# A change to a kernel

A Trainium2 kernel in Tile. Each change is traced through the code before it is run; then its result is given, and at the end why.

## The inputs

From the reference program:

~~~python
D_MODEL = 1024
BATCH = 1
SEQ = 512
DEPTH = 2
HEAD_DIM = 64
GRID_W = 64
BLOCK = 128
NA_HEADS = 8
NA_ROW_K = 8
NA_COL_K = 16
SW_Q_HEADS = 8
SW_KV_HEADS = 2
SW_WINDOW = 128
DIFF_HEADS = 4
N_BRANCH = 3
BRANCH_W = 512
D_FF = 2816
ROPE_THETA = 10000.0
EPS = 1e-6
NEG = -1e30
A_W = NA_HEADS * HEAD_DIM
B_QW = SW_Q_HEADS * HEAD_DIM
B_KVW = SW_KV_HEADS * HEAD_DIM
C_QKW = 2 * DIFF_HEADS * HEAD_DIM
C_VW = DIFF_HEADS * 2 * HEAD_DIM
SPLIT_SIZES = (A_W, A_W, A_W, B_QW, B_KVW, B_KVW, C_QKW, C_QKW, C_VW, N_BRANCH * D_MODEL)
IN_COLS = sum(SPLIT_SIZES)
kernel_name = "hybrid_natten_swa_diffattn_macaron_encoder"
_drawn_inputs = setup_inputs
def setup_inputs(seed: int = 0) -> dict:
    key = jax.random.key(seed)
    ks = jax.random.split(key, 24)
    L, D, F = DEPTH, D_MODEL, D_FF
    def nrm(k, shape, scale):
        return jax.random.normal(k, shape, jnp.float32) * scale
    def gain(k, n):
        return 1.0 + nrm(k, (L, n), 0.05)
    return {
        "x": nrm(ks[0], (BATCH, SEQ, D), 1.0),
        "ffn1_pre_g": gain(ks[1], D),
        "ffn1_w_gu": nrm(ks[2], (L, D, 2 * F), D ** -0.5),
        "ffn1_w_down": nrm(ks[3], (L, F, D), F ** -0.5),
        "ffn1_post_g": gain(ks[4], D),
        "mix_pre_g": gain(ks[5], D),
        "w_in": nrm(ks[6], (L, D, IN_COLS), D ** -0.5),
        "na_rpb": nrm(ks[7], (L, NA_HEADS, 2 * NA_ROW_K - 1, 2 * NA_COL_K - 1), 0.5),
        "sw_sink": nrm(ks[8], (L, SW_Q_HEADS), 1.0),
        "diff_lambda_q1": nrm(ks[9], (L, HEAD_DIM), 0.1),
        "diff_lambda_k1": nrm(ks[10], (L, HEAD_DIM), 0.1),
        "diff_lambda_q2": nrm(ks[11], (L, HEAD_DIM), 0.1),
        "diff_lambda_k2": nrm(ks[12], (L, HEAD_DIM), 0.1),
        "diff_subln_g": gain(ks[13], 2 * HEAD_DIM),
        "w_branch": nrm(ks[14], (L, N_BRANCH, BRANCH_W, D), BRANCH_W ** -0.5),
        "b_gate": nrm(ks[15], (L, N_BRANCH, D), 0.1),
        "w_out": nrm(ks[16], (L, D, D), D ** -0.5),
        "mix_post_g": gain(ks[17], D),
        "ffn2_pre_g": gain(ks[18], D),
        "ffn2_w_gu": nrm(ks[19], (L, D, 2 * F), D ** -0.5),
        "ffn2_w_down": nrm(ks[20], (L, F, D), F ** -0.5),
        "ffn2_post_g": gain(ks[21], D),
    }
def setup_inputs(seed=0):
    import zlib
    import numpy as np
    out = dict(_drawn_inputs(seed))
    spreads = {}
    factors = {'sw_sink': 8.0, 'diff_lambda_q1': 2.938, 'ffn2_post_g': 2.669}
    for name, (base, spread) in spreads.items():
        noise = np.random.default_rng([zlib.crc32(name.encode()), seed]).standard_normal(out[name].shape)
        drawn = base * np.exp(spread * noise) if base else spread * noise
        out[name] = __import__('jax').numpy.asarray(drawn.astype(out[name].dtype))
    for name, factor in factors.items():
        out[name] = (out[name] * factor).astype(out[name].dtype)
    return out
~~~

## The kernel

This version passes the check below.

~~~python
import math
from contextlib import ExitStack
import numpy as np
import concourse.bass as bass
import concourse.tile as tile
from concourse import mybir
from concourse._compat import with_exitstack
F32 = mybir.dt.float32
F32R = mybir.dt.float32r
AF = mybir.ActivationFunctionType
ALU = mybir.AluOpType
AX = mybir.AxisListType
P = 128
L = 2
D = 1024
KD = D // P
T = 512
NT = T // P
FF = 2816
KF = FF // P
HALVES = (slice(0, T // 2), slice(T // 2, T))
WHOLE = slice(0, T)
EPS = 1e-6
NEG = -1e30
WB = 8
TAIL_FF, TAIL_MIX = 1, 2
AHEAD = 3
PAD_FF = -(TAIL_FF * KF) % 4
NBLOCKS = L * (
    2 * (2 * KF * KD + KF * KD + TAIL_FF * KF + PAD_FF) + 54 * KD + 3 * 4 * KD + KD * KD + TAIL_MIX * KD
)
NTILES = NBLOCKS // WB
QA, KA, VA, QB, KB, VB, QC, KC, VC, GL = 0, 4, 8, 12, 16, 17, 18, 22, 26, 30
COLS = {}
NCOLS = 0
for _l in range(L):
    for _n, _w in (
        ("ffn1_pre_g", 8),
        ("ffn1_post_g", 8),
        ("mix_pre_g", 8),
        ("mix_post_g", 8),
        ("ffn2_pre_g", 8),
        ("ffn2_post_g", 8),
        ("b_gate", 24),
        ("diff_subln_g", 1),
    ):
        COLS[_n, _l] = NCOLS
        NCOLS += _w
ROWN = ("diff_lambda_q1", "diff_lambda_k1", "diff_lambda_q2", "diff_lambda_k2", "sw_sink")
ROWW = 4 * 64 + 8
RPBW = 64
CONSTW = 384 + 128
TABLEW = 512 + 512 + 512 + 384
ORDER = """
qa0 qa1 aa0 qa2 aa1 qa3 ga0 aa2 kb ga1 ga2 ga3 aa3 qb0 ga4 ga5 ga6 ga7 ab0
qb1 ya0 ya1 ya2 ya3 ab1 qb2 ya4 ya5 ya6 ya7 ab2 qb3 qc0 ab3 qc1 gb0 ac0
gb1 yb0 yb1 qc2 gb2 yb2 ac1 gb3 yb3 gb4 yb4 qc3 gb5 yb5 ac2 gb6 yb6 gb7 yb7 ac3
gc0 gc1 fc yc0 yc1 gc2 yc2 gc3 yc3 gc4 yc4 gc5 yc5 gc6 yc6 gc7 yc7
"""
def window(i):
    return max(0, i - 1), min(NT, i + 2)
def shape_constants():
    t = np.zeros((P, TABLEW), np.float32)
    d = np.arange(P) % 64
    inv = np.float32(10000.0) ** (-np.arange(0, 64, 2, dtype=np.float32) / np.float32(64))
    ang = np.arange(T, dtype=np.float32)[None, :] * inv[d % 32][:, None]
    t[:, 0:512] = np.cos(ang)
    t[:, 512:1024] = np.sin(ang) * np.where(d < 32, -1.0, 1.0)[:, None]
    at = 1024
    ci = np.arange(P) % 16
    for i, deltas in ((0, (0, 1)), (3, (-1, 0)), (1, (-1, 0, 1))):
        q = 16 * i + ci
        start = np.clip(q - 8, 0, 48)
        for dl in deltas:
            k = 16 * (i + dl) + ci
            ok = (k[None, :] >= start[:, None]) & (k[None, :] < start[:, None] + 16)
            t[:, at : at + P] = np.where(ok, 0.0, NEG)
            at += P
    c = np.zeros((P, CONSTW), np.float32)
    at = 0
    q = np.arange(P)[:, None]
    for dl in (-1, 0, 1):
        k = P * dl + np.arange(P)[None, :]
        c[:, at : at + P] = np.where(np.abs(q - k) <= 128, 0.0, NEG)
        at += P
    c[:, at : at + P] = np.eye(P)
    return t, c
@with_exitstack
def encoder_kernel(ctx: ExitStack, tc: tile.TileContext, order, xT, wts, cols, rows, rpb, consts, tables, out):
    nc = tc.nc
    PSUM = bass.MemoryType.PSUM
    cp = ctx.enter_context(tc.tile_pool(name="cp", bufs=1))
    sb = ctx.enter_context(tc.tile_pool(name="sb", bufs=1))
    ps = ctx.enter_context(tc.tile_pool(name="ps", bufs=1, space=PSUM))
    dr = ctx.enter_context(tc.tile_pool(name="dr", bufs=1, space=bass.MemoryType.DRAM))
    phase = [None]
    BUFS = {"h": 8, "x": 24, "t": 6, "r": 2, "wr": 3, "wh": 4, "wl": 4}
    ABUFS = {"f": {"a": 2 * KF}, "m": {"rr": 3, "tx": 5, "st": 16, "g": 10, "s": 2, "pt": 4}}
    PBUFS = {"mm": 3, "at": 4, "o": 1}
    def open_phase(kind):
        pool = ExitStack()
        phase[0] = (kind, pool.enter_context(tc.tile_pool(name=nm("ph"), bufs=1, reuse_waits="tile")))
        return pool
    serial = [0]
    def nm(s):
        serial[0] += 1
        return f"{s}{serial[0]}"
    def big(tag, dt=F32, shape=(P, T), name="v"):
        if tag in BUFS:
            return sb.tile(list(shape), dt, tag=tag, name=nm(name), bufs=BUFS[tag])
        kind, pool = phase[0]
        return pool.tile(list(shape), dt, tag=tag, name=nm(name), bufs=ABUFS[kind][tag])
    def small(tag, w=4, bufs=4):
        return sb.tile([P, w], F32, tag=tag, name=nm(tag), bufs=bufs)
    def bank(tag):
        return ps.tile([P, T], F32, tag=tag, name=nm(tag), bufs=PBUFS[tag])
    V, A, G, PE = nc.vector, nc.scalar, nc.gpsimd, nc.tensor
    def f(t):
        return t.bitcast(F32)
    cons = cp.tile([P, CONSTW], F32, tag="cons", name="cons")
    colt = cp.tile([P, NCOLS], F32, tag="colt", name="colt")
    rowt = cp.tile([P, L, ROWW], F32, tag="rowt", name="rowt")
    ones = cp.tile([P, P], F32, tag="ones", name="ones")
    half = cp.tile([P, NCOLS], F32, tag="half", name="half")
    nlam = cp.tile([P, L], F32, tag="nlam", name="nlam")
    nsink = cp.tile([P, L, 8], F32, tag="nsink", name="nsink")
    gsub = cp.tile([P, L], F32, tag="gsub", name="gsub")
    dummy = cp.tile([P, 1], F32, tag="dummy", name="dummy")
    maskB = cons[:, 0:384]
    ident = cons[:, 384:512]
    h = [big("h", name="h") for _ in range(KD)]
    nc.scalar.dma_start(colt, cols)
    nc.scalar.dma_start(cons, consts)
    for hs in HALVES:
        for b in range(KD):
            nc.sync.dma_start(h[b][:, hs], xT[b * P : (b + 1) * P, hs])
    G.memset(ones, 1.0)
    V.tensor_scalar(out=half, in0=colt, scalar1=0.5, scalar2=None, op0=ALU.mult)
    def col(name, l, b=0, t=None):
        c = COLS[name, l] + b
        return (colt if t is None else t)[:, c : c + 1]
    HB = WB // 2
    stream = {"raw": None, "ready": [], "made": 0, "ahead": AHEAD}
    def ensure(n):
        while stream["made"] < min(n, NTILES * 2):
            i = stream["made"]
            if i % 2 == 0:
                raw = sb.tile([P, WB, P], F32, tag="wr", name=nm("wr"), bufs=BUFS["wr"])
                nc.sync.dma_start(raw.rearrange("p a b -> p (a b)"), wts[i // 2])
                stream["raw"] = raw
            raw = stream["raw"][:, i % 2 * HB : i % 2 * HB + HB, :]
            hi, lo = (sb.tile([P, HB, P], F32R, tag=t, name=nm(t), bufs=BUFS[t]) for t in ("wh", "wl"))
            A.activation(hi, raw, AF.Copy)
            V.tensor_tensor(out=lo, in0=raw, in1=f(hi), op=ALU.subtract)
            stream["ready"].append((hi, lo))
            stream["made"] += 1
    def wblk(name, l, r, c):
        n = len(order)
        if n % HB == 0:
            ensure(n // HB + 1 + stream["ahead"])
            stream["tile"] = stream["ready"].pop(0)
        order.append((name, l, r, c))
        hi, lo = stream["tile"]
        return hi[:, n % HB, :], lo[:, n % HB, :]
    def mm3(acc, w, x, start, stop):
        PE.matmul(acc, w[0], x[0], start=start, stop=False)
        PE.matmul(acc, w[0], x[1], start=False, stop=False)
        PE.matmul(acc, w[1], x[0], start=False, stop=stop)
    def dense(blocks, X, tags=("mm",), cs=WHOLE, accs=None, ws=None):
        accs = accs or [bank(tags[i % len(tags)]) for i in range(len(blocks))]
        n = len(X)
        kept = []
        for k in range(n):
            x = X[k][0][:, cs], X[k][1][:, cs]
            for i, (acc, (name, l, r0, c)) in enumerate(zip(accs, blocks)):
                w = ws[k * len(blocks) + i] if ws else wblk(name, l, r0 + k, c)
                kept.append(w)
                mm3(acc[:, cs], w, x, k == 0, k == n - 1)
        return (accs, kept) if cs == HALVES[0] else accs
    def dense1(name, l, c, X, r0=0, tag="mm"):
        return dense([(name, l, r0, c)], X, (tag,))[0]
    def split(src, tag="a", scale=None, shape=(P, T)):
        hi = big(tag, F32R, shape, name="hi")
        lo = big(tag, F32R, shape, name="lo")
        if scale is None:
            A.activation(hi, src, AF.Copy)
            V.tensor_tensor(out=lo, in0=src, in1=f(hi), op=ALU.subtract)
        else:
            A.activation(hi, src, AF.Copy, scale=scale)
            V.scalar_tensor_tensor(out=lo, in0=src, scalar=scale, in1=f(hi), op0=ALU.mult, op1=ALU.subtract)
        return hi, lo
    def inv_rms(parts, n, nt, extra=None):
        tot = bank("o")
        for t in range(nt):
            c = slice(t * P, (t + 1) * P)
            for i, sq in enumerate(parts):
                PE.matmul(tot[:, t : t + 1], sq[:, c], ones[:, 0:1], start=i == 0, stop=i == len(parts) - 1)
        ms, r = small("ms"), small("rs")
        if extra is None:
            V.tensor_scalar(out=ms[:, :nt], in0=tot[:, :nt], scalar1=1.0 / n, scalar2=EPS, op0=ALU.mult, op1=ALU.add)
        else:
            V.scalar_tensor_tensor(
                out=ms[:, :nt], in0=tot[:, :nt], scalar=1.0 / n, in1=extra, op0=ALU.mult, op1=ALU.add
            )
        A.activation(r[:, :nt], ms[:, :nt], AF.Sqrt)
        V.reciprocal(out=r[:, :nt], in_=r[:, :nt])
        dg = big("t", name="dg")
        for t in range(nt):
            V.tensor_scalar(
                out=dg[:, t * P : (t + 1) * P], in0=ident, scalar1=r[:, t : t + 1], scalar2=None, op0=ALU.mult
            )
        rep = bank("at")
        PE.matmul(rep[:, : nt * P], ones, dg[:, : nt * P], start=True, stop=True)
        return rep[:, : nt * P], ms
    class Squares:
        def __init__(self, eng):
            self.eng = eng
            self.acc, self.last, self.seen = None, [None, None], []
        def add(self, src, cs=WHOLE, last=False):
            if not last and cs not in self.seen and WHOLE not in self.seen:
                if self.acc is None:
                    self.acc = big("t", name="ss")
                self.seen.append(cs)
                A.activation(self.acc[:, cs], src, AF.Square)
                return
            sq = big("t", name="sq")
            A.activation(sq[:, cs], src, AF.Square)
            if last:
                for i, hs in enumerate(HALVES):
                    if cs == WHOLE or cs == hs:
                        self.last[i] = sq
            else:
                self.eng.tensor_tensor(out=self.acc[:, cs], in0=self.acc[:, cs], in1=sq[:, cs], op=ALU.add)
    def begin(update, gcol, first, X):
        s = Squares(V)
        accs = ws = None
        for i, hs in enumerate(HALVES):
            for b in range(KD):
                update(i, b)
                hi, lo = X[b]
                A.activation(hi[:, hs], h[b][:, hs], AF.Copy, scale=gcol(b))
                V.scalar_tensor_tensor(
                    out=lo[:, hs], in0=h[b][:, hs], scalar=gcol(b), in1=f(hi)[:, hs], op0=ALU.mult, op1=ALU.subtract
                )
            if i == 0:
                update(1, None)
                accs, ws = dense(first, X, ("mm", "at"), hs)
            else:
                dense(first, X, (), hs, accs, ws)
        for hs in HALVES:
            for b in range(KD):
                s.add(h[b][:, hs], hs, last=b == KD - 1)
        return accs, s
    def finish_rms(s, want_e2):
        rB = big("r", name="rB")
        e2 = small("e2", NT, 2) if want_e2 else None
        for i, hs in enumerate(HALVES):
            rep, ms = inv_rms([s.acc[:, hs], s.last[i][:, hs]], D, 2)
            V.tensor_copy(rB[:, hs], rep)
            if want_e2:
                V.tensor_scalar(out=e2[:, 2 * i : 2 * i + 2], in0=ms[:, :2], scalar1=EPS, scalar2=None, op0=ALU.mult)
        return rB, e2
    def fresh():
        return [(big("x", F32R, name="hi"), big("x", F32R, name="lo")) for _ in range(KD)]
    def end(name, l, X, group, tail, gcol, e2):
        y = [big("x", name="y") for _ in range(KD)]
        s = Squares(G)
        def take(b, acc, cs):
            V.tensor_scalar(out=y[b][:, cs], in0=acc[:, cs], scalar1=gcol(b), scalar2=None, op0=ALU.mult)
            s.add(acc[:, cs], cs, last=b == KD - 1)
        for m in range(0, KD - tail, group):
            n = min(group, KD - tail - m)
            for b, acc in enumerate(dense([(name, l, 0, m + i) for i in range(n)], X, ("mm", "at"))):
                take(m + b, acc, WHOLE)
        def scales(i):
            hs = HALVES[i]
            extra = e2[:, 2 * i : 2 * i + 2] if e2 is not None else None
            return inv_rms([s.acc[:, hs], s.last[i][:, hs]], D, 2, extra)[0]
        def part(i):
            for m in range(KD - tail, KD):
                acc = dense([(name, l, 0, m)], X, ("mm",) if m % 2 else ("at",), HALVES[i])
                acc = acc[0][0] if i == 0 else acc[0]
                take(m, acc, HALVES[i])
        A.activation(dummy, y[KD - tail - 1][:, 0:1], AF.Sqrt, scale=0.0)
        part(0)
        reps = [scales(0)]
        part(1)
        def update(i, b):
            hs = HALVES[i]
            if b is None:
                reps.append(scales(1))
                return
            V.tensor_tensor(out=y[b][:, hs], in0=y[b][:, hs], in1=reps[i], op=ALU.mult)
            G.tensor_tensor(out=h[b][:, hs], in0=h[b][:, hs], in1=y[b][:, hs], op=ALU.add)
        return update
    def align():
        while len(order) % HB:
            order.append(order[-1])
    def ffn(l, which, update):
        gu, dn = f"ffn{which}_w_gu", f"ffn{which}_w_down"
        X = fresh()
        firsts = [(gu, l, 0, 0), (gu, l, 0, KF)]
        (g0, u0), s = begin(update, lambda b: col(f"ffn{which}_pre_g", l, b), firsts, X)
        rB, e2 = finish_rms(s, True)
        act = []
        def finish(pg, pu):
            t = big("t", name="t")
            V.tensor_tensor(out=t, in0=pg, in1=rB, op=ALU.mult)
            A.activation(t, t, AF.Silu)
            V.tensor_tensor(out=t, in0=t, in1=pu, op=ALU.mult)
            act.append(split(t, "a"))
        finish(g0, u0)
        for m in range(1, KF):
            finish(dense1(gu, l, m, X), dense1(gu, l, KF + m, X, tag="at"))
        update = end(dn, l, act, 2, TAIL_FF, lambda b: col(f"ffn{which}_post_g", l, b, half), e2)
        align()
        return update
    def perm(ap):
        return ap.rearrange("p (r j c) -> p j r c", r=8, j=4)
    def natural(ap):
        return ap.rearrange("p (j r c) -> p j r c", r=8, j=4)
    def stacks(x, both):
        hi, lo = split(x, "tx")
        res = []
        for s in range(2):
            own = slice(64 * s, 64 * s + 64)
            st = big("st", F32R, name="st")
            nc.sync.dma_start(f(st)[0:64], f(hi)[own])
            nc.sync.dma_start(f(st)[64:128], f(lo)[own])
            sw = None
            if both:
                sw = big("st", F32R, name="sw")
                nc.sync.dma_start(f(sw)[0:64], f(lo)[own])
                nc.sync.dma_start(f(sw)[64:128], f(hi)[own])
            res.append((st, sw))
        return res
    def turn(x, heads):
        tp = bank("at")
        for b in range(NT):
            PE.transpose(tp[:, b * P : (b + 1) * P], x[:, b * P : (b + 1) * P], ident)
        if heads == 2:
            v = [big("st", F32R, (P, 2, 2, P), name="v") for _ in range(2)]
            for g in range(2):
                src = tp[:, g * 256 : g * 256 + 256].rearrange("p (b h d) -> p b h d", b=2, h=2)
                vv = v[g].rearrange("p b h (e d) -> p b h e d", e=2)
                A.activation(vv[:, :, :, 0, :], src, AF.Copy)
                V.tensor_tensor(out=vv[:, :, :, 1, :], in0=src, in1=f(v[g]).rearrange("p b h (e d) -> p b h e d", e=2)[:, :, :, 0, :], op=ALU.subtract)
            return lambda j, s: v[j // 2][:, j % 2, s, :]
        return split(tp, "st")
    def softmax_pv(sq, sk, vof, bias, scale, sink, odst, oview):
        ss, nmx = [], small("nmx")
        sall, at = big("s", shape=(P, NT * T), name="s"), 0
        for i in range(NT):
            j0, j1 = window(i)
            n = (j1 - j0) * P
            sp = bank("at")[:, :n]
            qs = sq[0][:, i * P : (i + 1) * P]
            PE.matmul(sp, qs, sk[0][:, j0 * P : j1 * P], start=True, stop=False)
            PE.matmul(sp, qs, sk[1][:, j0 * P : j1 * P], start=False, stop=True)
            s = sall[:, at : at + n]
            at += n
            V.tensor_tensor_reduce(
                out=s, in0=sp, in1=bias(i), scale=-1.0, scalar=3e38, op0=ALU.add, op1=ALU.min,
                accum_out=nmx[:, i : i + 1],
            )
            ss.append(s)
        if sink is not None:
            V.tensor_scalar(out=nmx, in0=nmx, scalar1=scale, scalar2=sink[1], op0=ALU.mult, op1=ALU.min)
        l = small("l")
        for i in range(NT):
            A.activation(ss[i], ss[i], AF.Exp, scale=-scale, bias=nmx[:, i : i + 1], accum_out=l[:, i : i + 1])
        if sink is not None:
            es = small("es")
            A.activation(es, nmx, AF.Exp, bias=sink[0])
            V.tensor_tensor(out=l, in0=l, in1=es, op=ALU.add)
        V.reciprocal(out=l, in_=l)
        for i in range(NT):
            V.tensor_scalar(out=ss[i], in0=ss[i], scalar1=l[:, i : i + 1], scalar2=None, op0=ALU.mult)
        op = bank("o")
        for j in range(NT):
            i0, i1 = window(j)
            n = (i1 - i0) * P
            tp = bank("at")[:, :n]
            for i in range(i0, i1):
                c = (j - window(i)[0]) * P
                PE.transpose(tp[:, (i - i0) * P : (i - i0 + 1) * P], ss[i][:, c : c + P], ident)
            hi, lo = split(tp, "pt", shape=(P, n))
            o = op[:, i0 * P : i1 * P]
            PE.matmul(o, vof(j), hi, start=j == 0, stop=False, skip_group_check=True)
            PE.matmul(o, vof(j), lo, start=False, stop=j == NT - 1, skip_group_check=True)
        t = big("t", shape=(64, T), name="ot")
        A.activation(t, op[64:128, :], AF.Copy)
        V.tensor_tensor(out=odst, in0=oview(op[0:64, :]), in1=oview(t), op=ALU.add)
    def rope(acc, cosR, sinR):
        raw = big("tx", name="raw")
        A.activation(raw, acc, AF.Copy)
        sh = big("tx", name="sh")
        for q in range(4):
            o = q ^ 1
            nc.sync.dma_start(sh[32 * q : 32 * q + 32], raw[32 * o : 32 * o + 32])
        x = big("tx", name="x")
        V.tensor_tensor(out=x, in0=acc, in1=cosR, op=ALU.mult)
        G.tensor_tensor(out=sh, in0=sh, in1=sinR, op=ALU.mult)
        V.tensor_tensor(out=x, in0=x, in1=sh, op=ALU.add)
        return x
    def mixer(l, update):
        w = "w_in"
        X = fresh()
        firsts = [(w, l, 0, QA), (w, l, 0, KA)]
        (q0, k0), s = begin(update, lambda b: col("mix_pre_g", l, b), firsts, X)
        rB, _ = finish_rms(s, False)
        kept = [dr.tile([P, T], F32, tag="kept", name=nm("kept"), bufs=KD) for _ in range(KD)]
        for b in range(KD):
            nc.sync.dma_start(kept[b], h[b])
        rB8 = big("rr", name="rB8")
        cosR = big("rr", name="cosR")
        sinR = big("rr", name="sinR")
        G.tensor_scalar(out=rB8, in0=rB, scalar1=0.125, scalar2=None, op0=ALU.mult)
        masks = {}
        for dst, c0, tag in ((cosR, 0, "tx"), (sinR, 512, "tx")):
            tab = big(tag, name="tab")
            nc.sync.dma_start(tab, tables[:, c0 : c0 + T])
            G.tensor_tensor(out=dst, in0=tab, in1=rB, op=ALU.mult)
        for c0, n in ((0, 512), (512, 384)):
            m = big("g", name="mask")
            nc.sync.dma_start(m[:, :n], tables[:, 1024 + c0 : 1024 + c0 + n])
            for b in range(0, n, P):
                masks[(c0 + b) // P] = m[:, b:]
        def biases(hd):
            raw = big("g", name="braw")
            nc.sync.dma_start(raw, bass.AP(rpb.tensor, (l * 8 + hd) * 16 * RPBW, [[RPBW, 8], [1, 16], [1, 8 * RPBW]]))
            edge = big("g", name="bedge")
            mid = big("g", shape=(P, 3 * P), name="bmid")
            def put(dst, m0, d0, nd):
                src = raw[:, 7 * RPBW + 47 - 16 * d0 :]
                (ps0, pn), _ = src.ap
                V.tensor_tensor(
                    out=dst.rearrange("p (d r c) -> p d r c", r=8, c=16),
                    in0=bass.AP(src.tensor, src.offset, [[ps0, pn], [-16, nd], [-RPBW, 8], [-1, 16]]),
                    in1=masks[m0][:, : nd * P].rearrange("p (d r c) -> p d r c", r=8, c=16),
                    op=ALU.add,
                )
            put(edge[:, 0:256], 0, 1, 2)
            put(edge[:, 256:512], 2, 0, 2)
            put(mid, 4, 0, 3)
            return lambda i: edge[:, 0:256] if i == 0 else edge[:, 256:512] if i == NT - 1 else mid
        def scaled(acc, r, p):
            x = big("tx", name="x")
            if p:
                V.tensor_tensor(out=natural(x), in0=perm(acc), in1=perm(r), op=ALU.mult)
            else:
                V.tensor_tensor(out=x, in0=acc, in1=r, op=ALU.mult)
            return x
        OT = {}
        def qkv_a(q, k, v):
            sq, sk = stacks(scaled(q, rB8, True), False), stacks(scaled(k, rB, True), True)
            return sq, sk, turn(scaled(v, rB, True), 2)
        def attn_a(p, sq, sk, vof):
            o = big("t", name="o")
            for s in range(2):
                softmax_pv(
                    sq[s], sk[s], lambda j, s=s: vof(j, s), biases(2 * p + s), 1.0, None,
                    perm(o[64 * s : 64 * s + 64, :]), natural,
                )
            OT["a", p] = split(o, "h")
        def bias_b(i):
            return maskB[:, P:] if i == 0 else maskB[:, : 2 * P] if i == NT - 1 else maskB
        def attn_b(p, sq, skb, vofb):
            o = big("t", name="o")
            for s in range(2):
                hd = 2 * p + s
                kv = hd // 4
                softmax_pv(
                    sq[s], skb[kv], lambda j, kv=kv: vofb(j, kv), bias_b, 0.125,
                    (rowt[:, l, 256 + hd : 257 + hd], nsink[:, l, hd : hd + 1]),
                    o[64 * s : 64 * s + 64, :], lambda ap: ap,
                )
            OT["b", p] = split(o, "g")
        oc, totc = [], []
        def attn_c(sq, sk, v):
            vh, vl = v
            aa = []
            sall = big("s", shape=(P, NT * T), name="s")
            for i in range(NT):
                pm = []
                lc = small("lc", 2)
                nm2 = small("nm2", 2)
                for s in range(2):
                    sp = bank("at")
                    qs = sq[s][0][:, i * P : (i + 1) * P]
                    PE.matmul(sp, qs, sk[s][0], start=True, stop=False)
                    PE.matmul(sp, qs, sk[s][1], start=False, stop=True)
                    V.tensor_reduce(out=nm2[:, s : s + 1], in_=sp, axis=AX.X, op=ALU.max)
                    V.tensor_scalar(
                        out=nm2[:, s : s + 1], in0=nm2[:, s : s + 1], scalar1=-0.125, scalar2=None, op0=ALU.mult
                    )
                    e = big("tx", name="e") if s else sall[:, i * T : (i + 1) * T]
                    A.activation(
                        e, sp, AF.Exp, scale=0.125, bias=nm2[:, s : s + 1], accum_out=lc[:, s : s + 1]
                    )
                    pm.append(e)
                V.reciprocal(out=lc, in_=lc)
                V.tensor_scalar(
                    out=pm[1], in0=pm[1], scalar1=lc[:, 1:2], scalar2=nlam[:, l : l + 1], op0=ALU.mult, op1=ALU.mult
                )
                V.scalar_tensor_tensor(
                    out=pm[0], in0=pm[0], scalar=lc[:, 0:1], in1=pm[1], op0=ALU.mult, op1=ALU.add
                )
                aa.append(pm[0])
            op = bank("o")
            for j in range(NT):
                tp = bank("at")
                for i in range(NT):
                    PE.transpose(tp[:, i * P : (i + 1) * P], aa[i][:, j * P : (j + 1) * P], ident)
                hi, lo = split(tp, "pt")
                js = slice(j * P, (j + 1) * P)
                PE.matmul(op, vh[:, js], hi, start=j == 0, stop=False)
                PE.matmul(op, vh[:, js], lo, start=False, stop=False)
                PE.matmul(op, vl[:, js], hi, start=False, stop=j == NT - 1)
            o = big("h", name="oc")
            V.tensor_copy(o, op)
            oc.append(o)
            sqt = big("t", name="sqt")
            A.activation(sqt, op, AF.Square)
            tot = bank("at")
            for t in range(NT):
                PE.matmul(tot[:, t : t + 1], sqt[:, t * P : (t + 1) * P], ones[:, 0:1], start=True, stop=True)
            ms = small("msc")
            V.tensor_scalar(out=ms, in0=tot[:, :NT], scalar1=1.0 / P, scalar2=EPS, op0=ALU.mult, op1=ALU.add)
            totc.append(ms)
        gate, merged = {}, [None] * KD
        def gates(n, *ms):
            for m in ms:
                pg = dense1(w, l, GL + n * KD + m, X)
                t = big("x" if n == 0 else "g", name="gate")
                V.tensor_tensor(out=t, in0=pg, in1=rB, op=ALU.mult)
                A.activation(t, t, AF.Tanh, scale=0.5, bias=col("b_gate", l, n * KD + m, half))
                gate[n, m] = t
        def combine(n, key, *ms):
            for m in ms:
                py = dense1("w_branch", l, m, [OT[key, k] for k in range(4)], r0=n * 4)
                t = gate.pop((n, m))
                V.scalar_tensor_tensor(out=t, in0=t, scalar=1.0, in1=py, op0=ALU.add, op1=ALU.mult)
                if n == 0:
                    merged[m] = t
                else:
                    G.tensor_tensor(out=merged[m], in0=merged[m], in1=t, op=ALU.add)
        def unit(n, key, *ms):
            for m in ms:
                gates(n, m)
                combine(n, key, m)
        def qkv_b(c):
            return stacks(rope(dense1(w, l, c, X), cosR, sinR), c == KB)
        def qkv_c(hd):
            sq = stacks(rope(dense1(w, l, QC + hd, X), cosR, sinR), False)
            sk = stacks(rope(dense1(w, l, KC + hd, X), cosR, sinR), True)
            return sq, sk, turn(scaled(dense1(w, l, VC + hd, X), rB, False), 1)
        def finish_c():
            for hd in range(4):
                A.activation(totc[hd], totc[hd], AF.Sqrt)
                V.reciprocal(out=totc[hd], in_=totc[hd])
                dg = big("t", name="dg")
                for t in range(NT):
                    V.tensor_scalar(
                        out=dg[:, t * P : (t + 1) * P], in0=ident, scalar1=totc[hd][:, t : t + 1], scalar2=None, op0=ALU.mult
                    )
                rep = bank("at")
                PE.matmul(rep, ones, dg, start=True, stop=True)
                V.scalar_tensor_tensor(
                    out=oc[hd], in0=oc[hd], scalar=gsub[:, l : l + 1], in1=rep, op0=ALU.mult, op1=ALU.mult
                )
                OT["c", hd] = split(oc[hd], "g")
        held = {}
        def do(u):
            kind, i = u[:2], int(u[2:] or 0)
            if kind == "qa":
                held[u] = qkv_a(q0, k0, dense1(w, l, VA, X)) if i == 0 else qkv_a(
                    *[dense1(w, l, c + i, X) for c in (QA, KA, VA)]
                )
            elif kind == "kb":
                held["kb"] = qkv_b(KB), turn(scaled(dense1(w, l, VB, X), rB, False), 2)
            elif kind == "qb":
                held[u] = qkv_b(QB + i)
            elif kind == "qc":
                held[u] = qkv_c(i)
            elif kind == "aa":
                attn_a(i, *held.pop(f"qa{i}"))
            elif kind == "ab":
                attn_b(i, held.pop(f"qb{i}"), *held["kb"])
            elif kind == "ac":
                attn_c(*held.pop(f"qc{i}"))
            elif kind == "fc":
                finish_c()
            elif kind[0] == "g":
                gates("abc".index(kind[1]), i)
            elif kind[0] == "y":
                combine("abc".index(kind[1]), kind[1], i)
        for u in ORDER.split():
            do(u)
        for b in range(KD):
            h[b] = big("h", name="h")
            nc.sync.dma_start(h[b], kept[b])
        M = [split(merged[m], "st", 0.5) for m in range(KD)]
        return end("w_out", l, M, 3, TAIL_MIX, lambda b: col("mix_post_g", l, b), None)
    def prepare():
        nc.sync.dma_start(rowt.rearrange("p a b -> p (a b)"), rows.partition_broadcast(P))
        for l in range(L):
            lam_init = 0.8 - 0.6 * math.exp(-0.3 * l)
            e = small("lam", 2, 2)
            for i in range(2):
                pr = small("lampr", 64, 2)
                V.tensor_tensor(out=pr, in0=rowt[:, l, 128 * i : 128 * i + 64], in1=rowt[:, l, 128 * i + 64 : 128 * i + 128], op=ALU.mult)
                V.tensor_reduce(out=e[:, i : i + 1], in_=pr, axis=AX.X, op=ALU.add)
            A.activation(e, e, AF.Exp)
            V.tensor_tensor(out=nlam[:, l : l + 1], in0=e[:, 1:2], in1=e[:, 0:1], op=ALU.subtract)
            V.tensor_scalar(out=nlam[:, l : l + 1], in0=nlam[:, l : l + 1], scalar1=-lam_init, scalar2=None, op0=ALU.add)
            V.tensor_scalar(out=nsink[:, l, :], in0=rowt[:, l, 256:264], scalar1=-1.0, scalar2=None, op0=ALU.mult)
            V.tensor_scalar(
                out=gsub[:, l : l + 1], in0=col("diff_subln_g", l), scalar1=1.0 - lam_init, scalar2=None, op0=ALU.mult
            )
    def update(i, b):
        pass
    for l in range(L):
        with open_phase("f"):
            update = ffn(l, 1, update)
        if l == 0:
            prepare()
        with open_phase("m"):
            update = mixer(l, update)
        with open_phase("f"):
            update = ffn(l, 2, update)
    update(1, None)
    for i, hs in enumerate(HALVES):
        for b in range(KD):
            update(i, b)
            nc.sync.dma_start(out[b * P : (b + 1) * P, hs], h[b][:, hs])
    assert len(order) == NBLOCKS, (len(order), NBLOCKS)
def build(order):
    import concourse.bacc as bacc
    nc = bacc.Bacc("TRN2", target_bir_lowering=False, num_devices=1)
    shapes = {
        "xT": (D, T),
        "wts": (NTILES, P, WB * P),
        "cols": (P, NCOLS),
        "rows": (L * ROWW,),
        "rpb": (L * 8 * 16 * RPBW,),
        "consts": (P, CONSTW),
        "tables": (P, TABLEW),
    }
    args = [nc.dram_tensor(f"in_{n}_dram", s, F32, kind="ExternalInput").ap() for n, s in shapes.items()]
    args.append(nc.dram_tensor("out_0_dram", (D, T), F32, kind="ExternalOutput").ap())
    with tile.TileContext(nc) as tc:
        encoder_kernel(tc, order, *args)
    return nc
def layout(order, inputs):
    a = {n: np.asarray(v) for n, v in inputs.items()}
    wts = np.empty((NTILES, P, WB, P), np.float32)
    for i, (name, l, r, c) in enumerate(order):
        m = a[name][l]
        m = m.reshape(-1, m.shape[-1])
        wts[i // WB, :, i % WB, :] = m[r * P : (r + 1) * P, c * P : (c + 1) * P]
    cols = np.empty((P, NCOLS), np.float32)
    for (n, l), c in COLS.items():
        v = a[n][l].reshape(-1, P)
        cols[:, c : c + len(v)] = v.T
    rows = np.concatenate([a[n][l].reshape(-1) for l in range(L) for n in ROWN])
    rpb = np.zeros((L, 8, 16, RPBW), np.float32)
    rpb[:, :, :15, 16 : 16 + 31] = a["na_rpb"][..., ::-1, ::-1]
    tables, consts = shape_constants()
    return {
        "in_xT_dram": np.ascontiguousarray(a["x"].reshape(T, D).T),
        "in_wts_dram": wts.reshape(NTILES, P, WB * P),
        "in_cols_dram": cols,
        "in_rows_dram": np.ascontiguousarray(rows),
        "in_rpb_dram": rpb.reshape(-1),
        "in_consts_dram": consts,
        "in_tables_dram": tables,
    }
def kernel(**inputs):
    from concourse.bass_utils import run_bass_kernel_spmd
    order = []
    nc = build(order)
    r = run_bass_kernel_spmd(nc, [layout(order, inputs)], core_ids=[0])
    return np.ascontiguousarray(r.results[0]["out_0_dram"].T).reshape(1, T, D)
~~~

## The check

Each version is built for the chip and then run in the instruction-level simulator with its race detector on. The run must end, and the outputs must be finite and agree with the reference within bounds. A version can fail by a data race, a semaphore race, a deadlock, NaN or inf, wrong values, a read of memory that it has not written, or a refusal by the build. The simulator fills memory that was never written with NaN and refuses most reads of bytes that still belong to an earlier tile. Tile gives a tile its slot at its first write; tiles of one tag take their slots in the order in which the code first writes them, while other ready work may be reordered; a deadlock over slots is found when the kernel is built.

## Change 1, to the kernel above

~~~diff
--- before.py
+++ after.py
@@ -94,8 +94,8 @@
     ps = ctx.enter_context(tc.tile_pool(name="ps", bufs=1, space=PSUM))
     dr = ctx.enter_context(tc.tile_pool(name="dr", bufs=1, space=bass.MemoryType.DRAM))
     phase = [None]
-    BUFS = {"h": 8, "x": 24, "t": 6, "r": 2, "wr": 3, "wh": 4, "wl": 4}
-    ABUFS = {"f": {"a": 2 * KF}, "m": {"rr": 3, "tx": 5, "st": 16, "g": 10, "s": 2, "pt": 4}}
+    BUFS = {"h": 8, "x": 24, "t": 6, "r": 2, "wr": 2, "wh": 6, "wl": 6}
+    ABUFS = {"f": {"a": 2 * KF}, "m": {"rr": 3, "tx": 4, "st": 15, "g": 10, "s": 2, "pt": 4}}
     PBUFS = {"mm": 3, "at": 4, "o": 1}
     def open_phase(kind):
         pool = ExitStack()
@@ -299,8 +299,8 @@
     def ffn(l, which, update):
         gu, dn = f"ffn{which}_w_gu", f"ffn{which}_w_down"
         X = fresh()
-        firsts = [(gu, l, 0, 0), (gu, l, 0, KF)]
-        (g0, u0), s = begin(update, lambda b: col(f"ffn{which}_pre_g", l, b), firsts, X)
+        firsts = [(gu, l, 0, 0), (gu, l, 0, KF), (gu, l, 0, 1)]
+        (g0, u0, g1), s = begin(update, lambda b: col(f"ffn{which}_pre_g", l, b), firsts, X)
         rB, e2 = finish_rms(s, True)
         act = []
         def finish(pg, pu):
@@ -310,7 +310,8 @@
             V.tensor_tensor(out=t, in0=t, in1=pu, op=ALU.mult)
             act.append(split(t, "a"))
         finish(g0, u0)
-        for m in range(1, KF):
+        finish(g1, dense1(gu, l, KF + 1, X, tag="at"))
+        for m in range(2, KF):
             finish(dense1(gu, l, m, X), dense1(gu, l, KF + m, X, tag="at"))
         update = end(dn, l, act, 2, TAIL_FF, lambda b: col(f"ffn{which}_post_g", l, b, half), e2)
         align()
@@ -406,8 +407,8 @@
     def mixer(l, update):
         w = "w_in"
         X = fresh()
-        firsts = [(w, l, 0, QA), (w, l, 0, KA)]
-        (q0, k0), s = begin(update, lambda b: col("mix_pre_g", l, b), firsts, X)
+        firsts = [(w, l, 0, QA), (w, l, 0, KA), (w, l, 0, VA)]
+        first, s = begin(update, lambda b: col("mix_pre_g", l, b), firsts, X)
         rB, _ = finish_rms(s, False)
         kept = [dr.tile([P, T], F32, tag="kept", name=nm("kept"), bufs=KD) for _ in range(KD)]
         for b in range(KD):
@@ -574,7 +575,7 @@
         def do(u):
             kind, i = u[:2], int(u[2:] or 0)
             if kind == "qa":
-                held[u] = qkv_a(q0, k0, dense1(w, l, VA, X)) if i == 0 else qkv_a(
+                held[u] = qkv_a(*first) if i == 0 else qkv_a(
                     *[dense1(w, l, c + i, X) for c in (QA, KA, VA)]
                 )
             elif kind == "kb":
~~~

### Trace

**Step 1. The hunks.**
- `BUFS`: `wr` 3 to 2, `wh` and `wl` 4 to 6 (SBUF, pool `sb`).
- `ABUFS["m"]`: `tx` 5 to 4, `st` 16 to 15 (the mixer's phase pool).
- `ffn`: `firsts` gains `(gu, l, 0, 1)` and the result is unpacked into three. `finish(g1, dense1(... KF + 1 ..., tag="at"))` is new, and the loop starts at 2.
- `mixer`: `firsts` gains VA. `first` holds three banks, tags mm, at, mm.
- `do("qa0")`: `qkv_a(*first)` replaces the call that built VA by `dense1`.

**Step 2. Space.** A `wr` tile is 8·128·4 = 4096 bytes per partition, and a `wh` or `wl` tile is 4·128·4 = 2048. Pool `sb` changes by −4096 + 4·2048 = +4096. The mixer phase was (3+5+16+10)·2048 + 2·8192 + 4·2048 = 94208 and becomes 90112. The ffn phase is 44·2048 = 90112, as before. The larger phase shrinks by 4096 and `sb` grows by 4096, so the peak is exactly what it was. No space refusal arises here.

**Step 3. Block counts and order.** In ffn, gate and up consume 24 (three firsts) + 8 (u1) + 20·16 = 352 = 2·22·8 blocks. In the mixer VA's 8 blocks only move earlier, so 54·8 stands. `layout` is built from `order`, so the reordered stream carries the matching weights. The assertion on `NBLOCKS` holds.

**Step 4. Kept weights.** Do the 24 kept blocks outlive their slots? `begin` starts with `len(order) % 4 == 0`: ffn aligns, and the mixer's 432 + 96 + 64 + 16 is a multiple of 4. So 24 blocks are six half-tiles, and `wh` and `wl` have six slots. The index `ws[k * len(blocks) + i]` uses 3 and matches the k-major order of `kept`. At n = 20 `ensure` asks for 5+1+3 = 9 half-tiles. The seventh waits for the first half-tile's second-half matmuls. Those follow the first half's matmuls into the same banks, whose six half-tiles have their slots, and need the splits of X and `update(1, b)`; neither of these two takes a weight slot, so that other ready work can go first.

**Step 5. `wr` at 2.** Half-tiles 7 and 8 come from the fourth raw tile, which needs the second raw tile's halves 3 and 4 converted. The ninth needs the fifth raw tile, which waits for halves 5 and 6. All of these precede the block, so no cycle forms.

**Step 6. PSUM in `begin`.** After a mixer tail, the `at` order is m6 of part 0, rep0, m6 of part 1, rep1, u0, then two reps of `finish_rms`. With four slots, u0 takes the slot of the first m6 bank, already read by `take`. The next rep can take rep0's slot, freed by `update(0, b)`. For `mm` the order is m7, m7, g0, g1 over three slots; g1 reuses the first m7 bank. Each accumulation has its own bank. Its second-half `start=True` clears written-bits only, after the first half has stopped; the Trainium skill's PSUM page says such a start leaves the bank's other data alone. The three results go to `finish` or `qkv_a` in the right roles.

**Step 7. `tx` at 4.** `rope` takes raw, sh and x; `stacks` then takes hi and lo. The fifth, lo, waits for raw, whose readers are the ACT-written tile's four DMAs into the already allocated sh. It frees without lo. `scaled` plus `split` takes three. In `attn_c`, one `e` is needed at a time. This tightens the overlap but forms no cycle.

**Step 8. `st` at 15 during attention.** `qkv_a` takes 2 (sq) + 4 (sk with sw) + 2 (v) = 8. After `qa0 qa1` the demand is 16, so qa1's v[1] has no slot. Can `aa0` run regardless? It needs `at`, of which qa1's transpose result holds one of four, plus `o`, `s`, `pt`, `t`, `g` and `h`, and no new `st`. It reads only qa0's eight tiles. After its first head's scores, three `st` tiles free and v[1] proceeds. The other sixteens are kb 6 + qb3 2 + qc0 8, then qc0 with qc1, qc1 with qc2, and qc2 with qc3. In each the missing tile is the last `lo` of `turn`, and `ab3` or the matching `ac` runs without it. These waits resolve.

**Step 9. `st` at the end of the mixer.** `M = [split(merged[m], "st", 0.5) for m in range(KD)]` writes 8 hi and 8 lo tiles, sixteen of one tag. With every attention tile released, M[0].hi to M[7].hi fill slots 1 to 15 in order. M[7].lo is the sixteenth. It needs one earlier M tile released.

When is M[0].hi released? `end("w_out", l, M, 3, TAIL_MIX, ...)` passes M to every `dense`: groups m = 0–2 and 3–5, then m = 6, 7 in `part(0)` and again in `part(1)`. All read every `X[k]`, so the last reader of M[0].hi is in `part(1)`, and likewise for each other M tile.

**Step 10. Could those readers run ahead of M[7].lo?** Each accumulation at k = 7 issues `PE.matmul(acc, w[0], x[1], ...)` with x[1] = M[7].lo, so none can finish without it. A bank is freed only after `take` has read the finished sum. The `mm` banks are wanted by m0, m2, m3, m5, m7 (part 0) and m7 (part 1): six tiles for three slots. At best m0, m2 and m3 start and stay unfinished. m5 gets no bank, so its reads of M[0] to M[7] never happen.

The cycle is: M[7].lo waits for an M tile's release; that waits for m5 and the tails; m5 waits for an `mm` bank; that waits for m0 to finish; m0 waits for M[7].lo. Reordering cannot break it, because M[7].lo has no other source of slots: `st` has `ABUFS["m"]["st"]` = 15, and `end` runs inside the same phase. The old count of 16 was exactly this demand.

**Step 11. Forecast.** The weight stream, PSUM rotation, sizes, roles and attention waits all close. The final split of `merged` does not: sixteen tiles that must live together have fifteen slots, on every schedule, already at layer 0. The build should report this slot deadlock before any value is computed. No earlier refusal was found.

Verdict before the run: it deadlocks (chance of passing: 3 in 100).

### Result

The version deadlocked.

~~~text
DeadlockException: Deadlock detected!
Tile lo1816_8096 (needed by I-8098, InstTensorScalarPtr from kernel.py::190) is waiting for a slot of tag 'st' of pool 'ph553' (bufs=15); all of that tag's slots are held by hi1801_8067, hi1803_8071, hi1805_8075, hi1807_8079, hi1809_8083, hi1811_8087, hi1813_8091, hi1815_8095, lo1802_8068, lo1804_8072, lo1806_8076, lo1808_8080, lo1810_8084, lo1812_8088, lo1814_8092.
Tile wr1861_8310 (needed by I-8311, InstDMACopy from kernel.py::149) is waiting for a slot of tag 'wr' of pool 'sb' (bufs=2); all of that tag's slots are held by wr1851_8242, wr1856_8276.
Tile wh1854_8260 (needed by I-8262, InstActivation from kernel.py::153) is waiting for a slot of tag 'wh' of pool 'sb' (bufs=6); all of that tag's slots are held by wh1833_8144, wh1836_8162, wh1838_8178, wh1841_8196, wh1849_8226, wh1852_8244.
Tile mm1848_8225 (needed by I-8236, InstMatmult from kernel.py::166) is waiting for a slot of tag 'mm' of pool 'ps' (bufs=3); all of that tag's slots are held by mm1825_8107, mm1827_8109, mm1846_8223.
If the tiles on a line above must be live at the same time, raise bufs= for their tag or give some of them another tag.
  line 683, in kernel: nc = build(order)
  line 653, in build: with tile.TileContext(nc) as tc:
~~~

## Trying a fix

Steps 9 and 10 found this: lo1816_8096 is M[7].lo, and hi1801_8067 to lo1814_8092 fill the fifteen st slots; the wr, wh and mm lines follow from it. A repair needs a sixteenth slot without new bytes; idle tx supplies two, whereas st=16 costs 2048 bytes.

~~~diff
--- before.py
+++ after.py
@@ -602,5 +602,5 @@
             h[b] = big("h", name="h")
             nc.sync.dma_start(h[b], kept[b])
-        M = [split(merged[m], "st", 0.5) for m in range(KD)]
+        M = [split(merged[m], "tx" if m == 0 else "st", 0.5) for m in range(KD)]
         return end("w_out", l, M, 3, TAIL_MIX, lambda b: col("mix_post_g", l, b), None)
     def prepare():
~~~

M[0] takes two of four tx slots, last used by the exponentials of ac3, which finish without M. The other seven pairs need fourteen of fifteen st slots, so all M tiles can live together. Shapes match and the space total stays unchanged. The remaining risk is code not yet reached: the wider begin after a mixer tail, with its PSUM rotation and kept weights. Steps 4 to 6 argue that it closes, so passing is likely. Chance of passing: 88 in 100.

The patched version passed the check.

The run confirms that the build closes and the outputs agree with the reference; the patched version was not run on a chip. The patch cures the fault for the check: fourteen tiles of `M` stay in fifteen `st` slots and two move to `tx`. Every count the change set stands. The move adds no wait that the data did not already impose: the last value of `merged[0]` needs `OT["c", 3]`, so every exponential of `ac3` in `tx` has been read before that split can start.

## Why change 1 failed

A tag needs at least as many slots as it has tiles that must be live at once. The rule comes from the code and the message: `end` reads every pair of `M` in every output column, so no pair is released before the tail. The kernel before the change splits the same sixteen tiles and was protected by `"st": 16`, exactly that demand.

On a chip. The build stops while the instructions are being ordered, so no program exists and nothing reaches a chip.

The trace in hindsight. Steps 9 and 10 decided it: they named the tile that waits and the chain of waits behind it.

Step 8 is false in "The other sixteens are kb 6 + qb3 2 + qc0 8, then qc0 with qc1, qc1 with qc2, and qc2 with qc3". `ORDER` also holds qa1 with qa2 and qa2 with qa3, 16 each, where the missing tile is v[1], not the last `lo`; the argument given for qa0 and qa1 covers them.

The patched version keeps `st` at 15 and passes, which bears out step 8's conclusion that the attention waits resolve, in both layers. It also keeps the counts and the wider `begin` of steps 2 to 7, whose space, rotation and values the run accepts.

To carry over. When a change lowers a tag's `bufs`, recount every use of that tag in its pool, including a late list of splits that one later stage reads whole, and not only the uses in the attention loops.
